# A change to a kernel

A Trainium2 kernel in Tile. Each change is traced through the code before it is run; then its result is given, and at the end why.

## The inputs

From the reference program:

~~~python
D_MODEL = 1024
BATCH = 1
SEQ = 256
DEPTH = 2
D_MIX = D_MODEL
S5_WIDTH = D_MIX // 4
S5_GROUP = 16
S5_NGROUPS = S5_WIDTH // S5_GROUP
S5_STATE = 64
SSD_WIDTH = (3 * D_MIX) // 8
SSD_HEADDIM = 64
SSD_HEADS = SSD_WIDTH // SSD_HEADDIM
SSD_NGROUPS = 2
SSD_STATE = 128
SSD_CHUNK = 128
GDN_WIDTH = D_MIX - S5_WIDTH - SSD_WIDTH
GDN_HEADDIM = 64
GDN_HEADS = GDN_WIDTH // GDN_HEADDIM
GDN_CHUNK = 64
CONV_K = 4
D_FF = 3584
N_EXPERTS = 8
TOP_K = 2
N_DENSE = (DEPTH + 1) // 2
N_MOE = DEPTH // 2
EPS = 1e-6
SSD_CONV_DIM = SSD_WIDTH + 2 * SSD_NGROUPS * SSD_STATE
GDN_CONV_DIM = 3 * GDN_WIDTH
IN_SIZES = (S5_WIDTH, SSD_WIDTH, SSD_CONV_DIM, SSD_HEADS, GDN_CONV_DIM, GDN_WIDTH, GDN_HEADS, GDN_HEADS)
D_IN_PROJ = sum(IN_SIZES)
IN_SPLITS = tuple(sum(IN_SIZES[:i + 1]) for i in range(len(IN_SIZES) - 1))
kernel_name = "hymba_s5_ssd_gdn_moe_trunk"
_first_inputs = setup_inputs
_narrow_inputs = setup_inputs
~~~

The reference program's inputs, by name, type and shape:

~~~text
x: float32 [1, 256, 1024]
norm_mix: float32 [2, 1024]
w_in: float32 [2, 1024, 3090]
w_out: float32 [2, 1024, 1024]
s5_a_re: float32 [2, 16, 64]
s5_a_im: float32 [2, 16, 64]
s5_b_re: float32 [2, 16, 64, 16]
s5_b_im: float32 [2, 16, 64, 16]
s5_c_re: float32 [2, 16, 16, 64]
s5_c_im: float32 [2, 16, 16, 64]
s5_d: float32 [2, 16, 16]
s5_log_step: float32 [2, 16]
s5_w_glu: float32 [2, 256, 256]
s5_norm: float32 [2, 256]
ssd_conv_w: float32 [2, 4, 896]
ssd_conv_b: float32 [2, 896]
ssd_dt_bias: float32 [2, 6]
ssd_a_log: float32 [2, 6]
ssd_d: float32 [2, 6]
ssd_norm: float32 [2, 384]
gdn_conv_w: float32 [2, 4, 1152]
gdn_a_log: float32 [2, 6]
gdn_dt_bias: float32 [2, 6]
gdn_norm: float32 [2, 64]
norm_ffn: float32 [2, 1024]
ff_w_gate: float32 [1, 1024, 3584]
ff_w_up: float32 [1, 1024, 3584]
ff_w_down: float32 [1, 3584, 1024]
moe_router: float32 [1, 1024, 8]
moe_w_gate: float32 [1, 8, 1024, 3584]
moe_w_up: float32 [1, 8, 1024, 3584]
moe_w_down: float32 [1, 8, 3584, 1024]
norm_final: float32 [1024]
~~~

## The kernel

This version passes the check below. Parts that the changes do not touch are left out, as marked.

~~~python
import math
from contextlib import ExitStack, contextmanager
import concourse.bass as bass
import concourse.tile as tile
from concourse import mybir
from concourse._compat import with_exitstack
F32 = mybir.dt.float32
F32R = mybir.dt.float32r
BF = mybir.dt.bfloat16
I32 = mybir.dt.int32
U8 = mybir.dt.uint8
AF = mybir.ActivationFunctionType
OP = mybir.AluOpType
AX = mybir.AxisListType
EPS = 1e-6
D = 1024
S = 256
# ... lines 18 to 35 left out
def tile_hymba_trunk(ctx: ExitStack, tc: tile.TileContext, p: dict, out: bass.AP):
    nc = tc.nc
    const = ctx.enter_context(tc.tile_pool(name="const", bufs=1))
# ... lines 39 to 41 left out
    cur = {}
    class act:
        @staticmethod
        def tile(shape, dt, **kw):
            return cur['p'].tile(shape, dt, **kw)
# ... lines 47 to 54 left out
    def using(pool):
        old = cur['p']
        cur['p'] = pool
        yield
        cur['p'] = old
    @contextmanager
    def stage_pool(name, words, bufs, side="left"):
# ... lines 62 to 68 left out
    V, A, G, T = nc.vector, nc.scalar, nc.gpsimd, nc.tensor
    def ps(tag, name, shape=(128, 512), dt=F32):
        return psum.tile(list(shape), dt, tag=tag, name=name, bufs={"P": 2, "S": 2, "G": 4}[tag])
    col_i = act.tile([128, 128], I32, name="col_i")
    G.iota(col_i, pattern=[[1, 128]], base=0, channel_multiplier=0)
    row_i = act.tile([128, 128], I32, name="row_i")
    G.iota(row_i, pattern=[[0, 128]], base=0, channel_multiplier=1)
    ident = const.tile([128, 128], F32, name="ident")
    V.tensor_tensor(out=ident, in0=col_i, in1=row_i, op=OP.is_equal)
# ... lines 78 to 81 left out
    V.tensor_tensor(out=up_inc, in0=col_i, in1=row_i, op=OP.is_ge)
    lo_str = const.tile([128, 128], F32, name="lo_str")
    V.tensor_tensor(out=lo_str, in0=col_i, in1=row_i, op=OP.is_lt)
    neg_bf = const.tile([128, 128], BF, name="neg_bf")
    V.tensor_scalar(out=neg_bf, in0=lo_str, scalar1=-1e30, scalar2=None, op0=OP.mult)
    iota_f = const.tile([128, 128], F32, name="iota_f")
    V.tensor_scalar(out=iota_f, in0=col_i, scalar1=1, scalar2=None, op0=OP.add)
# ... lines 89 to 95 left out
    V.tensor_tensor(out=xr_i, in0=col_i, in1=row_i, op=OP.bitwise_xor)
    up_str = act.tile([128, 128], I32, name="up_str")
    V.tensor_tensor(out=up_str, in0=col_i, in1=row_i, op=OP.is_gt)
# ... lines 99 to 103 left out
        V.tensor_scalar(out=t_i, in0=xr_i, scalar1=lv, scalar2=None, op0=OP.logical_shift_right)
        V.tensor_scalar(out=t_i, in0=t_i, scalar1=1, scalar2=None, op0=OP.is_equal)
        V.tensor_tensor(out=m, in0=t_i, in1=up_str, op=OP.mult)
        lmask[b] = m
    X = const.tile([128, 2, D], F32, name="X")
# ... lines 109 to 146 left out
        V.tensor_scalar(out=half2, in0=par2[:, :72], scalar1=0.5, scalar2=None, op0=OP.mult)
        columns(rows1, par1[:, 32:114], 82)
        V.tensor_scalar(out=half1[:, 32:112], in0=par1[:, 32:112], scalar1=0.5, scalar2=None, op0=OP.mult)
        V.tensor_scalar(out=half1[:, 112:114], in0=par1[:, 112:114], scalar1=4.0, scalar2=None, op0=OP.mult)
        V.tensor_tensor(out=wr, in0=wr, in1=bc(par1[:, 24:32], NE), op=OP.mult)
# ... lines 152 to 158 left out
    def load(src, k, n, more=None, parts=1):
        slot = cur['ring'][cur['pos'] % len(cur['ring'])]
# ... lines 161 to 172 left out
    def stage(src, on=V):
# ... lines 174 to 182 left out
        A.activation(out=h, in_=src, func=AF.Copy)
        on.tensor_tensor(out=l, in0=src, in1=h.bitcast(F32), op=OP.subtract)
# ... lines 185 to 187 left out
        T.matmul(o, lhsT=lh, rhs=rh, start=start, stop=False)
        T.matmul(o, lhsT=lh, rhs=rl, start=False, stop=False)
        T.matmul(o, lhsT=ll, rhs=rh, start=False, stop=stop)
# ... lines 191 to 193 left out
        V.tensor_scalar(out=y.bitcast(I32), in0=a.bitcast(I32), scalar1=-0.5, scalar2=float(0x5f3759df),
                        op0=OP.mult, op1=OP.add)
        for _ in range(3):
# ... lines 197 to 200 left out
    def exact_exp(o, x, t, q):
        MG = 12582912.0
        V.tensor_scalar(out=t, in0=x, scalar1=1.0 / math.log(2.0), scalar2=MG, op0=OP.mult, op1=OP.add)
        V.tensor_scalar(out=t, in0=t, scalar1=-MG, scalar2=-126.0, op0=OP.add, op1=OP.max)
        V.tensor_scalar(out=t, in0=t, scalar1=127.0, scalar2=None, op0=OP.min)
        c1 = 0.693359375
        V.scalar_tensor_tensor(out=q, in0=t, scalar=-c1, in1=x, op0=OP.mult, op1=OP.add)
        V.scalar_tensor_tensor(out=q, in0=t, scalar=c1 - math.log(2.0), in1=q, op0=OP.mult, op1=OP.add)
        V.tensor_scalar(out=q, in0=q, scalar1=-0.36, scalar2=0.36, op0=OP.max, op1=OP.min)
        V.tensor_scalar(out=o, in0=q, scalar1=1.0 / 40320, scalar2=None, op0=OP.mult)
        for c in (5040, 720, 120, 24, 6, 2, 1):
            V.scalar_tensor_tensor(out=o, in0=o, scalar=1.0 / c, in1=q, op0=OP.add, op1=OP.mult)
        V.tensor_scalar(out=t.bitcast(I32), in0=t, scalar1=127.0, scalar2=2.0 ** 23, op0=OP.add, op1=OP.mult)
        V.scalar_tensor_tensor(out=o, in0=o, scalar=1.0, in1=t, op0=OP.add, op1=OP.mult)
# ... lines 215 to 217 left out
            j = act.tile([128, 512], F32, name="sqj", bufs=1)
            A.activation(out=j, in_=X[:, n, f * 512:f * 512 + 512], func=AF.Square, accum_out=ss[:, f:f + 1])
        a = act.tile([128, 1], F32, name=f"ms{n}")
        V.tensor_tensor(out=a, in0=ss[:, 0:1], in1=ss[:, 1:2], op=OP.add)
        V.tensor_scalar(out=a, in0=a, scalar1=1.0 / D, scalar2=EPS, op0=OP.mult, op1=OP.add)
# ... lines 223 to 227 left out
                j = act.tile([128, 512], F32, name="sqj", bufs=1)
                A.activation(out=j, in_=X[:, n, f * 512:f * 512 + 512], func=AF.Square, accum_out=ss[:, n, f:f + 1])
        a = (pool or act).tile([128, 2], F32, name="msr")
        V.tensor_tensor(out=a, in0=ss[:, :, 0], in1=ss[:, :, 1], op=OP.add)
        V.tensor_scalar(out=a, in0=a, scalar1=1.0 / D, scalar2=EPS, op0=OP.mult, op1=OP.add)
        return a, rsqrt(a, [128, 2], "xr", pool)
    def along(r, pool):
        pb = ps("G", "prb")
# ... lines 236 to 238 left out
        A.activation(out=rB, in_=pb[:, 0:S], func=AF.Copy)
# ... lines 240 to 251 left out
                pt = ps("G", "pthT")
# ... lines 253 to 276 left out
    def s5_small():
# ... lines 278 to 281 left out
        are, aim = par3[:, 0:16], par3[:, 16:32]
# ... lines 283 to 288 left out
        V.tensor_tensor(out=ang, in0=aim, in1=stp, op=OP.mult)
        MG = 12582912.0
        V.tensor_scalar(out=tmp, in0=ang, scalar1=1.0 / (2 * math.pi), scalar2=MG, op0=OP.mult, op1=OP.add)
        V.tensor_scalar(out=tmp, in0=tmp, scalar1=-MG, scalar2=None, op0=OP.add)
        c1 = 6.28125
        c2 = 0.0019350051879882812
# ... lines 295 to 298 left out
        V.tensor_scalar(out=ang, in0=ang, scalar1=PI_, scalar2=-PI_, op0=OP.min, op1=OP.max)
        V.scalar_tensor_tensor(out=tmp2, in0=ang, scalar=-1.0, in1=ang, op0=OP.mult, op1=OP.max)
        V.tensor_scalar(out=tmp2, in0=tmp2, scalar1=-1.0, scalar2=math.pi / 2, op0=OP.mult, op1=OP.add)
        A.activation(out=sn, in_=ang, func=AF.Sin)
        A.activation(out=cs, in_=tmp2, func=AF.Sin)
        ex = t16("ex")
        V.tensor_tensor(out=ex, in0=are, in1=stp, op=OP.mult)
        exact_exp(mag, ex, t16("ext"), t16("exq"))
        V.tensor_tensor(out=s5m4, in0=mag, in1=mag, op=OP.mult)
        V.tensor_tensor(out=s5m4, in0=s5m4, in1=s5m4, op=OP.mult)
        V.memset(s5pre[:, 0, :], 1.0)
        V.memset(s5pim[:, 0, :], 0.0)
        V.tensor_tensor(out=s5pre[:, 1, :], in0=mag, in1=cs, op=OP.mult)
        V.tensor_tensor(out=s5pim[:, 1, :], in0=mag, in1=sn, op=OP.mult)
        V.tensor_tensor(out=den, in0=are, in1=are, op=OP.mult)
        V.tensor_tensor(out=tmp, in0=aim, in1=aim, op=OP.mult)
        V.tensor_tensor(out=den, in0=den, in1=tmp, op=OP.add)
        V.reciprocal(out=den, in_=den)
        fre, fim = s5f[:, 0, :], s5f[:, 1, :]
        V.scalar_tensor_tensor(out=fre, in0=s5pre[:, 1, :], scalar=-1.0, in1=are, op0=OP.add, op1=OP.mult)
        V.tensor_tensor(out=tmp, in0=s5pim[:, 1, :], in1=aim, op=OP.mult)
        V.tensor_tensor(out=fre, in0=fre, in1=tmp, op=OP.add)
        V.tensor_tensor(out=fre, in0=fre, in1=den, op=OP.mult)
# ... lines 322 to 340 left out
        prev = (cs, sn)
        for k in range(1, 8):
# ... lines 343 to 350 left out
            prev = (c, s)
    def s5_prep(l, keep, ET, EB, EC, tag="S"):
# ... lines 353 to 364 left out
        rs = keep.tile([128, 8, 64], F32, name="rs")
# ... lines 366 to 419 left out
        for q in range(2):
            for g in range(2):
                r_ = slice(64 * g, 64 * g + 64)
                A.activation(out=cm[r_, q, :, 1:5, 16 * g:16 * g + 16], in_=cd[r_, q], func=AF.Copy)
                A.activation(out=cm[r_, q, :, 0, 16 * g:16 * g + 16], in_=cT[r_, q], func=AF.Copy,
                             scale=1.0 if q == 0 else -1.0)
# ... lines 426 to 445 left out
    def conv(src, rB, wcols, bias, dst, half=True):
# ... lines 447 to 449 left out
        acc = act.tile([128, S], F32, name="cacc", tag="cacc", bufs=2)
# ... lines 451 to 474 left out
    def proj_tok(src, hT, n_cols, tag, more=None):
        pts = [ps(tag, f"ptok{n}") for n in range(2)]
        for k4 in range(2):
            raw = load(src[512 * k4:512 * k4 + 512, :], 4, n_cols,
                       None if more is None else more[512 * k4:512 * k4 + 512, :])
            for k2 in range(2):
                w3 = stage(raw[:, 2 * k2:2 * k2 + 2, :])
                for n in range(2):
                    for kk in range(2):
                        k = 4 * k4 + 2 * k2 + kk
                        mm3(pts[n][:, :n_cols], tuple(h[:, k, n * 128:n * 128 + 128] for h in hT),
                            tuple(w[:, kk, :] for w in w3), k == 0, k == 7)
        return pts
    @contextmanager
    def s5scope(l):
# ... lines 490 to 492 left out
        with scope(f"s5w{l}", "right") as keep:
            with scope("s5p", "right"):
                *_, w = s5_prep(l, keep, *[{'G': G, 'V': V}[x] for x in S5E])
# ... lines 496 to 503 left out
    def layer_mix(l, pm):
# ... lines 505 to 538 left out
        mark('gate', l)
# ... lines 540 to 542 left out
        for n in range(2):
# ... lines 544 to 546 left out
            A.activation(out=beta[:, n, :], in_=ptz[n][:, 384:390], func=AF.Tanh, scale=rhal[n])
            thz = act.tile([128, 384], F32, name="thz", tag="tz", bufs=1)
            A.activation(out=thz, in_=ptz[n][:, 0:384], func=AF.Tanh, scale=rhal[n])
# ... lines 550 to 554 left out
        for q in range(5):
            wdth = 256 if q < 4 else 128
            raw = load(win[:, C_QKV + 256 * q:C_QKV + 256 * q + wdth], 8, wdth)
            pp = ps("G", "pqkv")
            proj_ch(raw, hT, pp)
            for c in range(wdth // 128):
                ch = 2 * q + c
                conv(pp[:, c * 256:c * 256 + 256], rB, gcols(ch), None, qkv_dst[ch], not SIL[l])
# ... lines 563 to 569 left out
        A.activation(out=e_, in_=e_, func=AF.Exp, scale=-1.0)
# ... lines 571 to 623 left out
        with scope("late", "right"):
# ... lines 625 to 744 left out
            def gdn_out(n):
# ... lines 746 to 751 left out
                V.tensor_reduce(out=mo, in_=tq, axis=AX.X, op=OP.add)
# ... lines 753 to 763 left out
                A.activation(out=mh, in_=v3, func=AF.Identity, scale=half1[:, 112 + l:113 + l])
# ... lines 765 to 810 left out
            with using(pm):
# ... lines 812 to 819 left out
                for c0, wdth, ch0 in ((C_B, 256, 3), (C_C, 256, 5), (C_XS, 256, 0), (C_XS + 256, 128, 2)):
                    raw = load(win[:, c0:c0 + wdth], 8, wdth)
                    pp = ps("P", "pxbc")
                    proj_ch(raw, hT, pp)
                    for c in range(wdth // 128):
                        ch = ch0 + c
                        conv(pp[:, c * 256:c * 256 + 256], rB, scols(ch), half1[:, 88 + l * 7 + ch:89 + l * 7 + ch], dst[ch])
# ... lines 827 to 829 left out
                for n in range(2):
                    tz = act.tile([128, 384], F32, name="tz", tag="tz", bufs=1)
                    A.activation(out=tz, in_=ptz[n][:, 0:384], func=AF.Tanh, scale=rhal[n])
                    V.scalar_tensor_tensor(out=zs_[:, n, :], in0=tz, scalar=1.0, in1=ptz[n][:, 0:384], op0=OP.add, op1=OP.mult)
            with using(pm):
                hscope.__exit__(None, None, None)
            mark('s5p', l)
            with s5scope(l) as s5w:
                mark('s5c', l)
                with scope("s5x", "right") if l == 0 else using(x5):
                    UV = act.tile([128, 8, 64], F32, name="UV", tag="UV")
                    puv = ps("S", "puv")
                    for b in range(4):
                        for i in range(4):
                            T.matmul(puv.rearrange("p (c i j) -> p c i j", c=2, i=4)[32 * b:32 * b + 32, :, i, :],
                                     lhsT=ident[:, 32 * i:32 * i + 32], rhs=UC[:, :, b, :], start=True, stop=True,
                                     tile_position=(0, 32 * b))
# ... lines 847 to 851 left out
                    rc, rs_ = (s5w[x].rearrange("p t j -> p (t j)") for x in ('rc', 'rs'))
# ... lines 853 to 889 left out
                    A.activation(out=y2, in_=y2, func=AF.Tanh, scale=math.sqrt(2.0 / math.pi))
# ... lines 891 to 894 left out
                    for i in range(4):
                        for b in range(4):
                            T.matmul(pyc.rearrange("p (c b j) -> p c b j", c=2, b=4)[32 * i:32 * i + 32, :, b, :],
                                     lhsT=ident[:, 32 * b:32 * b + 32], rhs=g2[:, i::4, :], start=True, stop=True,
                                     tile_position=(0, 32 * i))
# ... lines 900 to 907 left out
                    A.activation(out=tg, in_=pgl, func=AF.Tanh, scale=0.25)
# ... lines 909 to 940 left out
            with scope("ssd"):
                xdt = [act.tile([128, 6, 64], F32, name=f"xdt{n}") for n in range(2)]
                xD = [act.tile([128, 6, 64], F32, name=f"xD{n}") for n in range(2)]
                for n in range(2):
                    px = ps("P", "px")
                    for j in range(3):
                        T.transpose(px[:, j * 128:j * 128 + 128], xT[:, j, n * 128:n * 128 + 128], ident)
                    px3 = px[:, 0:384].rearrange("p (h d) -> p h d", h=6)
# ... lines 949 to 986 left out
                ms = act.tile([128, 4], F32, name="ms")
                for n in range(2):
# ... lines 989 to 1002 left out
                    V.tensor_reduce(out=ms[:, 2 * n:2 * n + 2], in_=tq.rearrange("p (g h) d -> p g (h d)", g=2), axis=AX.X, op=OP.add)
                if raw_x:
                    ge = act.tile([128, 2], F32, name="ge")
                    V.tensor_scalar(out=ge, in0=xa, scalar1=4 * EPS, scalar2=None, op0=OP.mult)
                    V.scalar_tensor_tensor(out=ms.rearrange("p (n g) -> p n g", n=2), in0=ms.rearrange("p (n g) -> p n g", n=2),
                                           scalar=1.0 / 192, in1=bc(ge, 2), op0=OP.mult, op1=OP.add)
                else:
                    V.tensor_scalar(out=ms, in0=ms, scalar1=1.0 / 192, scalar2=4 * EPS, op0=OP.mult, op1=OP.add)
                fs = rsqrt(ms, [128, 4], "fs")
                for n in range(2):
# ... lines 1013 to 1017 left out
                    for j in range(3):
# ... lines 1019 to 1021 left out
                        A.activation(out=mh, in_=src, func=AF.Identity, scale=wc)
# ... lines 1023 to 1029 left out
        accs = [[ps("SP"[n], f"acc{n}{f}") for f in range(2)] for n in range(2)]
        staged = {}
        seq = tuple(range(8))
        raw = {}
        for i, k in enumerate(seq):
            if k not in raw:
                two = k + 1 < 8 and i + 1 < 8 and seq[i + 1] == k + 1
                r = load(wo[128 * k:128 * k + (256 if two else 128), :], 2 if two else 1, 1024)
                for j in range(1 + two):
                    raw[k + j] = r[:, j:j + 1, :]
            staged[k] = stage(raw[k])
            if i < 5:
                order = [(k, n, f) for n in range(2) for f in range(2)]
            elif i == 7:
                order = [(kk, n, f) for n in range(2) for f in range(2) for kk in seq[5:]] if FF[0] else \
                    [(kk, n, f) for n in range(2) for kk in seq[5:] for f in range(2)]
            else:
                continue
            for kk, n, f in order:
                mx = (m5h[:, kk], m5l[:, kk]) if kk < 2 else [(mixs if kk < 5 else mixg)[:, q, (kk - 2) % 3] for q in range(2)]
                mm3(accs[n][f], tuple(m[:, n * 128:n * 128 + 128] for m in mx),
                    tuple(w[:, 0, f * 512:f * 512 + 512] for w in staged[kk]), kk == seq[0], kk == seq[7])
        mark('xadd', l)
        for n in range(2):
            for f in range(2):
                xs = X[:, n, f * 512:f * 512 + 512]
                V.tensor_tensor(out=xs, in0=xs, in1=accs[n][f], op=OP.add)
        mark(None, l)
    def ffn_dense(hT, pt, beside):
        wg, wu, wd = p['ff_w_gate'][0], p['ff_w_up'][0], p['ff_w_down'][0]
        accs = [[ps("PS"[n], f"acc{n}{f}") for f in range(2)] for n in range(2)]
        for m in range(7):
            gh = act.tile([128, 4, S], F32R, name="gh", bufs=2)
            glo = act.tile([128, 4, S], F32R, name="glo", bufs=2)
            for hf in range(2):
                pg, pu = ps("G", "pfg"), ps("G", "pfu")
                pgu = [(pp, load(w[:, m * 512 + hf * 256:m * 512 + hf * 256 + 256], 8, 256)) for pp, w in ((pg, wg), (pu, wu))]
                if FF[2] and m + hf == 0:
                    w3s = [stage(w, on=on) for (_, w), on in zip(pgu, ({0: (V, V), 1: (V, G), 2: (G, G), 3: (G, V)}[FF[3]]))]
                    for q, c, kh in ((0, 0, 0), (1, 0, 0), (0, 0, 1), (0, 1, 0), (0, 1, 1), (1, 0, 1), (1, 1, 0), (1, 1, 1)):
                        for k in range(4 * kh, 4 * kh + 4):
                            mm3(pgu[q][0][:, 256 * c:256 * c + 256], tuple(w[:, k, c * 128:c * 128 + 128] for w in w3s[q]),
                                tuple(h[:, k, :] for h in hT), k == 0, k == 7)
                else:
                    for pp, w in pgu:
                        proj_ch(w, hT, pp)
                if m + hf == 0:
                    with tc.high_priority(offset=FF[5]):
                        with using(pt):
                            _, r = rows_rstd()
# ... lines 1080 to 1085 left out
                hh = gh[:, hf * 2:hf * 2 + 2, :].rearrange("p c s -> p (c s)")
                hl = glo[:, hf * 2:hf * 2 + 2, :].rearrange("p c s -> p (c s)")
# ... lines 1088 to 1092 left out
            for c2 in range(2):
                w3.append(stage(load(wd[m * 512 + c2 * 256:m * 512 + c2 * 256 + 256, :], 2, 1024)))
                if m < 6:
                    order = [(c2 * 2 + cc, n, f) for cc in range(2) for n in range(2) for f in range(2)]
                elif FF[1]:
                    order = [(c, n, f) for n in range(2) for f in range(2) for c in range(4)] if c2 else ()
                else:
                    order = [(c, n, f) for n in range(2) for c in range(4) for f in range(2)] if c2 else ()
# ... lines 1101 to 1104 left out
        for n in range(2):
            for f in range(2):
                xs = X[:, n, f * 512:f * 512 + 512]
                V.scalar_tensor_tensor(out=xs, in0=accs[n][f], scalar=r[:, n:n + 1], in1=xs, op0=OP.mult, op1=OP.add)
    def route(cw, rk, cnt, r):
        caps = act.tile([1, 8], F32, name="caps")
        G.memset(caps, 16.0)
        for e in range(NE):
            if len(GROUPS[e]) > 1:
                G.memset(caps[:, e:e + 1], float(sum(n for _, n in GROUPS[e])))
# ... lines 1115 to 1117 left out
        for n in range(2):
            xT = act.tile([128, 2, 4, 128], F32, name="xT", bufs=2)
            for k4 in range(2):
                pt = ps("G", "ptxT")
                for kk in range(4):
                    k = k4 * 4 + kk
                    T.transpose(pt[:, kk * 128:kk * 128 + 128], X[:, n, k * 128:k * 128 + 128], ident)
                o = xT[:, k4].rearrange("p k s -> p (k s)")
                if k4:
# ... lines 1127 to 1131 left out
        with ExitStack() as st:
            if MO:
                st.enter_context(tc.issue_after(la.ins)), st.enter_context(tc.issue_after(lv.ins))
            _, rr = rows_rstd()
# ... lines 1136 to 1148 left out
        V.tensor_reduce(out=ng, in_=gt, axis=AX.X, op=OP.add)
# ... lines 1150 to 1160 left out
        def rest():
# ... lines 1162 to 1167 left out
            V.tensor_reduce(out=cnt[:, 8:9], in_=over, axis=AX.X, op=OP.max)
# ... lines 1169 to 1175 left out
            V.tensor_reduce(out=den, in_=cw, axis=AX.X, op=OP.add)
            V.reciprocal(out=den, in_=den)
            V.tensor_tensor(out=den, in0=den, in1=r, op=OP.mult)
            V.tensor_tensor(out=cw, in0=cw, in1=bc(den, 8), op=OP.mult)
        return rest
    FEW = 32
# ... lines 1182 to 1191 stand in the diff
        c_ = sum(PLACE[k_][1] for k_ in PLACE)
        for e_, f_ in batch_:
            PLACE[e_, f_] = (sum(v_[1] for v_ in PLACE.values()), dict(GROUPS[e_])[f_])
        BOUNDS.append((c_, sum(v_[1] for v_ in PLACE.values())))
    NCOL = BOUNDS[-1][1]
# ... lines 1197 to 1208 stand in the diff
            slot = cur['ring'][cur['pos'] % len(cur['ring'])]
            cur['pos'] += 1
            v = slot[:, :2048].rearrange("p (k n) -> p k n", k=2)
            src = wd[e][256 * i:256 * i + 256, :].rearrange("(p k) n -> p k n", k=2)
            if e == STEPS[-1][0] and i > 11:
                for k in range(2):
                    nc.sync.dma_start(v[:, k], src[:, k])
# ... lines 1216 to 1231 stand in the diff
        cw = act.tile([128, 2, 8], F32, name="cw")
        rk = act.tile([128, 2, 8], F32, name="rkk")
        cnt = act.tile([1, 10], I32, name="cnt")
        r = act.tile([128, 2], F32, name="r")
        RS = {k: i for i, k in enumerate(PLACE)}
        rsl = act.tile([128, len(RS) + 1], F32, name="rsl")
        G.memset(rsl, 1.0)
        cws = rsl[:, len(RS):]
        xs = act.tile([128, 8, NCOL - 128], F32, name="xs")
        xw = act.tile([128, 8, 256], F32R, name="xw")
        def one_hot(dst, n, e, first, on=G):
            io = iota_f[:, :n].unsqueeze(1).to_broadcast([128, dst.shape[2] // n, n])
            for i in range(2):
# ... lines 1245 to 1252 stand in the diff
            for n in range(2):
                T.transpose(pt[:, n * 128:n * 128 + 128], oh[:, n, :], ident)
            A.activation(out=ot.rearrange("p n s -> p (n s)"), in_=pt, func=AF.Copy)
            return ot
        def rows(e, first=0):
            o, n = PLACE[e, first]
            if n == 128:
# ... lines 1260 to 1268 stand in the diff
            def step(k):
# ... lines 1270 to 1278 stand in the diff
                    A.activation(out=hi, in_=px[:, :128], func=AF.Identity, scale=w)
                    V.scalar_tensor_tensor(out=lo, in0=px[:, :128], scalar=w, in1=hi.bitcast(F32), op0=OP.mult, op1=OP.subtract)
                    c += 128
                o = c - 128 * (c > PLACE[7, 0][0])
                A.activation(out=xs[:, k, o:o + c1 - c], in_=px[:, c - c0:], func=AF.Identity, scale=w)
            return [lambda k=k: step(k) for k in range(8)]
        def slot_scale(o, oh, r=r.unsqueeze(2)):
            m, k = o.shape[0], oh.shape[2]
            pr = ps("G", "prs", (128, 1))[:m]
            for i in range(0, m, k):
                for n in range(2):
# ... lines 1290 to 1302 stand in the diff
                one_hot(od, PLACE[e, first][1], e, first)
# ... lines 1304 to 1335 stand in the diff
                            T.matmul(pgu[q], lhsT=xw[:, k, xo:xo + 128], rhs=part[:, kk],
                                     start=k == 0 and xo == 0 and part is h, stop=k == 7 and part is l)
            def split_down(acc, h2, w, c2, m):
                for cc in range(2):
                    c = c2 * 2 + cc
                    h, l = (x[:, 0] for x in staged(w[:, cc:cc + 1]))
                    for part, q in ((h, 0), (h, 1), (l, 0)):
                        for f in range(2):
                            T.matmul(acc[f], lhsT=h2[:, q, c * 128:c * 128 + 128], rhs=part[:, f * 512:f * 512 + 512],
                                     start=m + c + q == 0 and part is h, stop=m == 6 and c == 3 and part is l)
            def turn_split(sg):
                pt = ps("G", "pmt")
                for c in range(4):
                    T.transpose(pt[:, c * 128:c * 128 + 128], of_block(sg, c), ident)
                h = act.tile([128, 2, 512], F32R, name="ht", tag="y", bufs=3)
# ... lines 1351 to 1365 stand in the diff
                A.activation(out=sg, in_=pgu[0], func=AF.Silu, scale=rs)
                V.tensor_tensor(out=sg, in0=sg, in1=pgu[1], op=OP.mult)
                return sg
# ... lines 1369 to 1375 left out
            def gated(pt, n, tag):
                v = pt[:, 0:8 * n].rearrange("p (c q s) -> p c q s", c=4, q=2)
                h = act.tile([128, 4, n], F32, name="hs", tag=tag)
                A.activation(out=h, in_=v[:, :, 0], func=AF.Silu)
                V.tensor_tensor(out=h, in0=h, in1=v[:, :, 1], op=OP.mult)
                return h
            def turn_half(g, tag):
                pt = ps("G", "pmts")
# ... lines 1384 to 1399 stand in the diff
                    for f in range(2):
                        T.matmul(acc[f], lhsT=h[:, c], rhs=w[:, cc, f * 512:f * 512 + 512], start=m == 0 and c == 0, stop=m == 6 and c == 3)
            def half_down(acc, h, w, c2, m):
                for cc in range(2):
                    c = c2 * 2 + cc
                    for f in range(2):
                        T.matmul(acc[64 * f:64 * f + 64], lhsT=h[:, c, :], rhs=w[:, cc, f * 512:f * 512 + 512],
                                 start=m == 0 and c == 0, stop=m == 6 and c == 3, tile_position=(0, 64 * f), skip_group_check=True)
            def few_down(acc, h, w, c2, m):
                for j in range(4):
                    f, cc = j // 2, j % 2
                    T.matmul(acc[32 * j:32 * j + 32], lhsT=h[:, c2 * 2 + cc, :], rhs=w[:, cc, f * 512:f * 512 + 512],
                             start=m + c2 == 0, stop=m == 6 and c2 == 1, tile_position=(0, 32 * j), skip_group_check=True)
            def put(e, pz, n, f):
                xs = X[:, n, f * 512:f * 512 + 512]
                V.scalar_tensor_tensor(out=xs, in0=pz, scalar=cw[:, n, e:e + 1], in1=xs, op0=OP.mult, op1=OP.add)
            def split(acc, by=None):
                y = act.tile([128, 2, 512], F32R, name="y", tag="y", bufs=3)
                if by is None:
                    A.activation(out=y[:, 0], in_=acc, func=AF.Copy)
                    V.tensor_tensor(out=y[:, 1], in0=acc, in1=y[:, 0].bitcast(F32), op=OP.subtract)
                else:
                    A.activation(out=y[:, 0], in_=acc, func=AF.Identity, scale=by)
                    V.scalar_tensor_tensor(out=y[:, 1], in0=acc, scalar=by, in1=y[:, 0].bitcast(F32), op0=OP.mult, op1=OP.subtract)
                return y
            def final(src, wF):
# ... lines 1426 to 1432 stand in the diff
                V.tensor_scalar(out=a, in0=a, scalar1=1.0 / D, scalar2=EPS, op0=OP.mult, op1=OP.add)
                q = rsqrt(a, [128, 2], "xr")
                for n in range(2):
                    o = act.tile([128, D], F32, name="of", tag="y", bufs=3)
# ... lines 1437 to 1440 left out
            pzs, ots = {}, {}
# ... lines 1442 to 1449 left out
            def put_back(e, wide, halves):
                hy = [(split(a), ot) for a, ot in halves]
                def half(f, yw):
                    for n in range(2):
                        pz = ps("G", "psc")
                        of = [(wide[1][:, n, :], yw[:, q]) for q in range(2)] if wide else []
                        of += [x for y, ot in hy for x in parts_of(y, ot, n, f)]
                        for j, (o, y) in enumerate(of):
                            T.matmul(pz, lhsT=o, rhs=y, start=j == 0, stop=j == len(of) - 1)
# ... lines 1459 to 1463 left out
            def put_wide(e, acc, ot):
                for f in range(2):
                    y = split(acc[f])
                    for n in range(2):
                        pz = ps("G", "psc")
                        for q in range(2):
                            T.matmul(pz, lhsT=ot[:, n, :], rhs=y[:, q], start=q == 0, stop=q == 1)
# ... lines 1471 to 1500 stand in the diff
                                for f in range(2):
# ... lines 1502 to 1545 stand in the diff
                        pzs[n, f] = ps("G", "psc")
                        T.matmul(pzs[n, f], lhsT=ident, rhs=X[:, n, f * 512:f * 512 + 512], start=True, stop=False)
                down(*prev)
# ... lines 1549 to 1555 stand in the diff
                    if m < 7:
                        pp = [[ps("G", "pmg") for q in range(2)] for t in range(nt)]
                        for k2 in range(4):
                            w = take()
                            for t in range(nt):
                                wide_up(pp[t], tiles[t][0], w, k2)
                        sgs = [gate(pp[t], tiles[t][2], f'gs{t}') for t in range(nt)]
                    if m > 0:
                        for c2 in range(2):
                            w = take()
                            for t in range(nt):
                                wide_down(acc[t], hts[t], w, c2, m - 1)
                    if m < 7:
                        hts = [turn(sg) for sg in sgs]
                for t in range(nt):
                    put_wide(e, acc[t], tiles[t][1])
            def general(x0, xt):
                V.tensor_copy(x0, X)
                for e in range(NE):
                    first = more(e, 128, xt[0], x0, 0)
                    n_tok = nc.values_load(cnt[0:1, e:e + 1], min_val=0, max_val=S)
                    with tc.If(n_tok > 128) as c:
                        expert(e, [first, more(e, 128, xt[1], x0)])
                    with c.Else():
                        expert(e, [first])
                final(lambda n, f: X[:, n, f * 512:f * 512 + 512], norm_weight())
            over = nc.values_load(cnt[0:1, 8:9], min_val=0, max_val=S)
            at = cur['pos']
# ... lines 1584 to 1587 left out
            with c.Else():
                cur['ring'], cur['pos'] = ring, at
# ... lines 1590 to 1593 left out
    for l in range(2):
        with scope(f"mix{l}") as pm:
            layer_mix(l, pm)
        if l == 0:
# ... lines 1598 to 1600 left out
            with stage_pool("stgf", 2048, 2, "right"), scope("ffn") as pm, scope("ffnT", "right") as pt:
# ... lines 1602 to 1604 left out
                with scope("s5p", "right") as p5:
                    cur['p'] = pm
                    prep = s5_prep(1, kp, G, G, G, "G")
                    def step():
                        with using(p5):
# ... lines 1610 to 1643 left out
~~~

## The check

Each version is built for the chip and then run in the instruction-level simulator with its race detector on. The run must end, and the outputs must be finite and agree with the reference within bounds. A version can fail by a data race, a semaphore race, a deadlock, NaN or inf, wrong values, a read of memory that it has not written, or a refusal by the build. The simulator fills memory that was never written with NaN and refuses most reads of bytes that still belong to an earlier tile. Tile gives a tile its slot at its first write; tiles of one tag take their slots in the order in which the code first writes them, while other ready work may be reordered; a deadlock over slots is found when the kernel is built.

## Change 1, to the kernel above

~~~diff
--- before.py
+++ after.py
@@ -1182,10 +1182,12 @@
     GROUPS = {e: [(0, 64)] for e in (2, 3, 4, 5, 6)}
     GROUPS.update({e: [(0, 64), (64, FEW)] for e in (0, 1)})
     GROUPS[7] = [(0, 128), (128, FEW)]
-    BESIDE = [(e, m) for e in (3, 4, 5) for m in range(7)]
-    STEPS = [(2, 0), (2, 1), (2, 2), (0, 0), (0, 1), (2, 3), (0, 2), (0, 3), (2, 4), (0, 4), (2, 5), (0, 5), (2, 6), (0, 6)]
-    STEPS += [x for m in range(7) for x in BESIDE[3 * m:3 * m + 1] + [(7, m)] + BESIDE[3 * m + 1:3 * m + 3]]
-    STEPS += [(1, 0), (6, 0), (1, 1), (6, 1), (1, 2), (1, 3), (6, 2), (1, 4), (6, 3), (1, 5), (6, 4), (1, 6), (6, 5), (6, 6)]
+    TWO = [(0, 1), (2, 3), (4, 5), (6,)]
+    BESIDE = [(e, ms) for e in (3, 4, 5) for ms in TWO]
+    STEPS = [(e, ms) for ms in TWO for e in (2, 0)]
+    for i_, x_ in enumerate(BESIDE):
+        STEPS += [x_] + [(7, (m_,)) for m_, at_ in enumerate((0, 1, 2, 4, 5, 6, 8)) if at_ == i_]
+    STEPS += [((1, 6)[j_ == '6'], TWO[i_]) for j_, i_ in zip('16161166', (0, 0, 1, 1, 2, 3, 2, 3))]
     BATCHES = [[(2, 0)], [(7, 0), (7, 128), (0, 0), (0, 64)], [(3, 0), (4, 0), (5, 0), (6, 0), (1, 0), (1, 64)]]
     PLACE, BOUNDS = {}, []
     for batch_ in BATCHES:
@@ -1197,12 +1199,13 @@
     def moe(ring):
         wg, wu, wd = p['moe_w_gate'][0], p['moe_w_up'][0], p['moe_w_down'][0]
         cur['ring'], cur['pos'] = ring, 0
-        def load_up(e, m, k2):
+        def load_up(e, ms, j):
             slot = cur['ring'][cur['pos'] % len(cur['ring'])]
             cur['pos'] += 1
-            v = slot[:, :2048].rearrange("p (k n) -> p k n", k=4)
+            two = len(ms)
+            v = slot[:, :2048].rearrange("p (q k n) -> p q k n", q=2, n=512 * two)
             for q, w in enumerate((wg, wu)):
-                nc.sync.dma_start(v[:, 2 * q:2 * q + 2], w[e][256 * k2:256 * k2 + 256, m * 512:m * 512 + 512]
+                nc.sync.dma_start(v[:, q], w[e][256 // two * j:256 // two * (j + 1), ms[0] * 512:ms[0] * 512 + 512 * two]
                                   .rearrange("(k p) n -> p k n", p=128))
             return v
         def load_down(e, i):
@@ -1216,16 +1219,13 @@
             else:
                 nc.sync.dma_start(v, src)
             return v
-        def ups(e, m):
-            return [lambda k2=k2: load_up(e, m, k2) for k2 in range(4)]
-        def downs(e, m):
-            return [lambda i=i: load_down(e, i) for i in (2 * m, 2 * m + 1)]
         def w_loads(steps):
-            out, prev = [], None
-            for x in steps:
-                out += ups(*x) + (downs(*prev) if prev else [])
-                prev = x
-            return out + downs(*prev)
+            out, prev = [], []
+            for e, ms in list(steps) + [(0, ())]:
+                out += [lambda e=e, ms=ms, j=j: load_up(e, ms, j) for j in range(4 * len(ms))]
+                out += prev
+                prev = [lambda e=e, i=i: load_down(e, i) for m in ms for i in (2 * m, 2 * m + 1)]
+            return out
         def of_block(g, c):
             return g[:, 256 * (c // 2) + c % 2:256 * (c // 2) + 256:2]
         wcol = par1[:, 24:32]
@@ -1245,8 +1245,9 @@
                 on.tensor_scalar(out=dst[:, i].rearrange("p (r n) -> p r n", n=n), in0=io, scalar1=rk[:, i, e:e + 1],
                                 scalar2=-float(first), op0=OP.subtract, op1=OP.is_equal)
         def gather(px, k, oh, src):
-            for n in range(2):
-                T.matmul(px, lhsT=src[:, n, k * 128:k * 128 + 128], rhs=oh[:, n, :], start=n == 0, stop=n == 1)
+            for i, x in enumerate(src):
+                for n in range(2):
+                    T.matmul(px, lhsT=x[:, n, k * 128:k * 128 + 128], rhs=oh[:, n, :], start=i + n == 0, stop=i + n == len(src))
         def turned(oh, **kw):
             ot = act.tile([128, 2, 128], F32R, name="ohT", **kw)
             pt = ps("G", "ptoh", (128, 256))
@@ -1260,9 +1261,11 @@
                 return xw
             o -= 128 * (o > PLACE[7, 0][0])
             return xs[:, :, o:o + n]
-        def take_in(b, on=G, **kw):
+        def take_in(b, on=G, parts=None, **kw):
             c0, c1 = BOUNDS[b]
-            oh = act.tile([128, 2, c1 - c0], F32, name="oh", **kw)
+            oh = act.tile([128, 2, c1 - c0], F32R if parts else F32, name="oh", **kw)
+            src = [X]
+            oh32 = oh.bitcast(F32) if parts else oh
             for e, first in BATCHES[b]:
                 o, n = PLACE[e, first]
                 one_hot(oh[:, :, o - c0:o - c0 + n], n, e, first, on)
@@ -1270,9 +1273,11 @@
                 if k == 7:
                     for e, first in BATCHES[b]:
                         o, n = PLACE[e, first]
-                        slot_scale(rsl[:max(64, n), RS[e, first]:RS[e, first] + 1], oh[:, :, o - c0:o - c0 + n])
+                        slot_scale(rsl[:max(64, n), RS[e, first]:RS[e, first] + 1], oh32[:, :, o - c0:o - c0 + n])
                 px = ps("G", "pxe")[:, :c1 - c0]
-                gather(px, k, oh, X)
+                if parts and k % 4 == 0:
+                    src[:] = parts(k)
+                gather(px, k % 4 if parts else k, oh, src)
                 c, w = c0, wcol[:, k:k + 1]
                 if BATCHES[b][0] == (7, 0):
                     hi, lo = xw[:, k, :128], xw[:, k, 128:]
@@ -1290,13 +1295,15 @@
                     T.matmul(pr[i:i + k], lhsT=oh[:, n], rhs=r[:, n], start=n == 0, stop=n == 1,
                              **(dict(tile_position=(0, i), skip_group_check=True) if k < m else {}))
             A.activation(out=o, in_=pr, func=AF.Copy)
+        pmoe = cur['p']
+        def with_moe(f):
+            with using(pmoe):
+                return f()
         with scope("nrm"):
             ready = [f() for f in w_loads(STEPS)[:len(ring)]]
             rest = route(cw, rk, cnt, r)
-            todo = take_in(0, V)
+            first = with_moe(lambda: take_in(0, V))
             rest()
-            for f in todo:
-                f()
         with scope("experts"):
             def back(e, first=0):
                 od = act.tile([128, 2, 128], F32, name="od", tag="t2_c", bufs=2)
@@ -1304,32 +1311,35 @@
                 def rest():
                     if e == STEPS[-1][0]:
                         slot_scale(cws, od, cw[:, :, e:e + 1])
-                    ots[e, first] = turned(od, tag="ohT", bufs=5)
+                    ots[e, first] = turned(od, tag="ohT", bufs=4)
                 return rest
             def more(e, n, x, x0, first=128):
                 oh = act.tile([128, 2, 128], F32, name="ohm", tag="t2_c", bufs=2)
                 one_hot(oh, n, e, first)
                 for k in range(8):
                     px = ps("G", "pxm", (128, n))
-                    gather(px, k, oh[:, :, :n], x0)
+                    gather(px, k, oh[:, :, :n], [x0])
                     A.activation(out=x[:, k], in_=px, func=AF.Identity, scale=wcol[:, k:k + 1])
                 rs = act.tile([128, 1], F32, name="rs", tag="rs", bufs=2)
                 slot_scale(rs, oh)
-                return x, turned(oh, tag="ohT", bufs=5), rs
+                return x, turned(oh, tag="ohT", bufs=4), rs
             def wide_up(pgu, x, w, k2):
                 for q in range(2):
                     for kk in range(2):
                         k = 2 * k2 + kk
-                        T.matmul(pgu[q], lhsT=x[:, k], rhs=w[:, 2 * q + kk, :], start=k == 0, stop=k == 7)
+                        T.matmul(pgu[q], lhsT=x[:, k], rhs=w[:, q, kk], start=k == 0, stop=k == 7)
             def staged(src):
                 h, l = (act.tile([128, 1024], F32R, name=t, tag=t, bufs=3).rearrange("p (k n) -> p k n", k=src.shape[1])
                         for t in ("his", "los"))
                 A.activation(out=h, in_=src, func=AF.Copy)
                 V.tensor_tensor(out=l, in0=src, in1=h.bitcast(F32), op=OP.subtract)
                 return h, l
+            def split_x(k):
+                h, l = staged(X[:, :, 128 * k:128 * k + 512])
+                return [h, l]
             def split_up(pgu, w, k2):
                 for q in range(2):
-                    h, l = staged(w[:, 2 * q:2 * q + 2])
+                    h, l = staged(w[:, q])
                     for part, xo in ((h, 0), (h, 128), (l, 0)):
                         for kk in range(2):
                             k = 2 * k2 + kk
@@ -1351,15 +1361,13 @@
                 A.activation(out=h[:, 0], in_=pt, func=AF.Copy)
                 V.tensor_tensor(out=h[:, 1], in0=pt, in1=h[:, 0].bitcast(F32), op=OP.subtract)
                 return h
-            def half_up(pp, x, w, k2):
-                for kk in range(2):
-                    k = 2 * k2 + kk
-                    for q in range(2):
-                        T.matmul(pp[64 * q:64 * q + 64], lhsT=x[:, k, :], rhs=w[:, 2 * q + kk, :], start=k == 0, stop=k == 7,
-                                 tile_position=(0, 64 * q), skip_group_check=True)
+            def half_up(pp, x, w, k):
+                for q in range(2):
+                    T.matmul(pp[64 * q:64 * q + 64], lhsT=x[:, k, :], rhs=w[q], start=k == 0, stop=k == 7,
+                             tile_position=(0, 64 * q), skip_group_check=True)
             def few_up(pp, x, w, k2):
                 for j in range(4):
-                    T.matmul(pp[32 * j:32 * j + 32], lhsT=x[:, 2 * k2 + j % 2, :], rhs=w[:, j, :], start=k2 == 0, stop=k2 == 3,
+                    T.matmul(pp[32 * j:32 * j + 32], lhsT=x[:, 2 * k2 + j % 2, :], rhs=w[j % 2][j // 2], start=k2 == 0, stop=k2 == 3,
                              tile_position=(0, 32 * j), skip_group_check=True)
             def gate(pgu, rs, tag):
                 sg = act.tile([128, 512], F32, name="sg", tag=tag)
@@ -1384,16 +1392,16 @@
                 for c in range(4):
                     T.transpose(pt[:, c * 128:c * 128 + 128], of_block(g, c), ident)
                 return gated(pt, 64, tag)
-            def turn_few(g):
+            def turn_few(g, tag):
                 pt = ps("G", "pmtf")
                 for c in range(4):
                     T.transpose(pt[:, c * 128:c * 128 + 128], of_block(g, c), ident)
                 v = pt.rearrange("p (c q j s) -> p (c q) j s", c=4, q=2, j=2)
-                t = act.tile([128, 8 * FEW], F32, name="tf", tag="tf")
+                t = g[:, :8 * FEW]
                 V.tensor_copy(t.rearrange("p (c s) -> p c s", s=FEW), v[:, :, 0])
                 V.tensor_tensor(out=t.rearrange("p (c s) -> p c s", s=FEW), in0=t.rearrange("p (c s) -> p c s", s=FEW),
                                 in1=v[:, :, 1], op=OP.add)
-                return gated(t, FEW, "hf")
+                return gated(t, FEW, tag)
             def wide_down(acc, h, w, c2, m):
                 for cc in range(2):
                     c = c2 * 2 + cc
@@ -1426,7 +1434,7 @@
                 ss = act.tile([128, 2, 2], F32, name="ssf")
                 for n in range(2):
                     for f in range(2):
-                        j = act.tile([128, 512], F32, name="sqj", tag="gsf")
+                        j = act.tile([128, 512], F32, name="sqj", tag="gf0")
                         A.activation(out=j, in_=src(n, f), func=AF.Square, accum_out=ss[:, n, f:f + 1])
                 a = ss[:, :, 0]
                 V.tensor_tensor(out=a, in0=a, in1=ss[:, :, 1], op=OP.add)
@@ -1471,30 +1479,30 @@
                         put(e, pz, n, f)
             def stream(ready):
                 acc, prev, late, turns = {}, None, [], {}
-                two, one = (take_in(b, tag="y", bufs=3) for b in (1, 2))
-                todo = [lambda i=i: [f() for f in two[i:i + 2]] for i in range(0, 8, 2)] + one
+                for f in first:
+                    f()
+                todo = [take_in(b, parts=split_x, tag="y", bufs=3) for b in (1, 2)]
+                todo = [todo[0]] + [todo[1][i:i + 3] for i in (0, 3, 6)]
                 loads = w_loads(STEPS)[len(ready):]
                 ready = list(ready)
                 def take():
                     return ready.pop(0) if ready else loads.pop(0)()
-                def gap():
-                    if todo:
-                        todo.pop(0)()
-                def down(e, m, hs):
+                def down(e, ms, hs):
                     split_ = GROUPS[e][0][1] == 128
-                    if m == 0:
+                    if ms[0] == 0:
                         acc[e] = [ps("P", "macc")] if len(GROUPS[e]) > 1 else [ps("S", "macc")]
                         if split_:
                             acc[e] = [acc[e] + [ps("P", "macc")]]
                         if len(GROUPS[e]) > 1:
                             acc[e].append(ps("PS"[split_], "maccf"))
-                    w = [take(), take()]
-                    for c2 in range(2):
-                        (split_down if split_ else half_down)(acc[e][0], hs[0], w[c2], c2, m)
-                    if len(hs) > 1:
+                    for m, h in zip(ms, hs):
+                        w = [take(), take()]
                         for c2 in range(2):
-                            few_down(acc[e][1], hs[1], w[c2], c2, m)
-                    if (e, m) == STEPS[-1]:
+                            (split_down if split_ else half_down)(acc[e][0], h[0], w[c2], c2, m)
+                        if len(h) > 1:
+                            for c2 in range(2):
+                                few_down(acc[e][1], h[1], w[c2], c2, m)
+                    if (e, ms) == STEPS[-1]:
                         y = split(acc[e][0], cws)
                         for n in range(2):
                             for q in range(2):
@@ -1502,44 +1510,72 @@
                                     o, v = parts_of(y, ots[e, 0], n, f)[q]
                                     T.matmul(pzs[n, f], lhsT=o, rhs=v, start=False, stop=q == 1)
                         final(lambda n, f: pzs[n, f], cur['wF'])
-                    elif m == 6:
+                    elif ms[-1] == 6:
                         assert not todo
-                        of = [(a, ots[e, first]) for a, (first, _) in zip(acc[e], GROUPS[e])]
+                        of = [(a, ots[e, f]) for a, (f, _) in zip(acc[e], GROUPS[e])]
                         late.extend(put_back(e, of[0], of[1:]) if split_ else put_back(e, None, of))
-                for e, m in STEPS:
+                def up(e, ms):
                     split_, few = GROUPS[e][0][1] == 128, len(GROUPS[e]) > 1
-                    rs = [rsl[:, RS[e, first]:RS[e, first] + 1] for first, _ in GROUPS[e]]
-                    pgu = [ps("G", "pmg") for _ in range(1 + split_)]
-                    pgf = ps("G", "pmf") if few else None
+                    rs = [rsl[:, RS[e, f]:RS[e, f] + 1] for f, _ in GROUPS[e]]
+                    pgu = [ps("G", "pmg") for _ in range(1 + split_) for _ in ms]
+                    pgf = [ps("G", "pmf") for _ in ms] if few else None
                     for k4 in range(2):
-                        w = [take(), take()]
-                        for k2 in range(2):
+                        for k2 in (2 * k4, 2 * k4 + 1):
+                            if len(ms) == 2:
+                                w2 = [take(), take()]
+                                w = [[[v[:, q, 0, 512 * i:512 * i + 512] for q in range(2)] for v in w2] for i in range(2)]
+                            else:
+                                v = take()
+                                w = [[[v[:, q, kk] for q in range(2)] for kk in range(2)]]
+                            wf = w if len(ms) == 2 else wf + w if k2 % 2 else w
                             if split_:
-                                split_up(pgu, w[k2], 2 * k4 + k2)
+                                split_up(pgu, v, k2)
                             else:
-                                half_up(pgu[0], rows(e, 0), w[k2], 2 * k4 + k2)
+                                for kk in range(2):
+                                    for i in range(len(ms)):
+                                        half_up(pgu[i], rows(e, 0), w[i][kk], 2 * k2 + kk)
+                            if few and (len(ms) == 2 or k2 % 2):
+                                for i, x in enumerate(wf):
+                                    if len(ms) == 2:
+                                        few_up(pgf[i], rows(e, GROUPS[e][1][0]), x, k2)
+                                    else:
+                                        few_up(pgf[0], rows(e, GROUPS[e][1][0]), x, k2 - 1 + i)
+                    out = []
+                    for i in range(len(ms)):
+                        if split_:
+                            g = gate(pgu, rs[0], "gs0")
+                        else:
+                            g = act.tile([128, 512], F32, name="gs", tag=f"gs{i}")
+                            A.activation(out=g, in_=pgu[i], func=AF.Identity, scale=rs[0])
+                        gf = None
                         if few:
-                            for k2 in range(2):
-                                few_up(pgf, rows(e, GROUPS[e][1][0]), w[k2], 2 * k4 + k2)
-                        if late:
-                            late.pop(0)()
-                    if split_:
-                        g = gate(pgu, rs[0], "gs0")
-                    else:
-                        g = act.tile([128, 512], F32, name="gs", tag="gs0")
-                        A.activation(out=g, in_=pgu[0], func=AF.Identity, scale=rs[0])
-                    if few:
-                        gf = act.tile([128, 512], F32, name="gs", tag="gsf")
-                        V.tensor_scalar(out=gf, in0=pgf, scalar1=rs[1], scalar2=None, op0=OP.mult)
-                    gap()
+                            gf = act.tile([128, 512], F32, name="gs", tag=f"gf{i}")
+                            V.tensor_scalar(out=gf, in0=pgf[i], scalar1=rs[1], scalar2=None, op0=OP.mult)
+                        out.append((g, gf))
+                    return out
+                for e, ms in STEPS:
+                    gs = up(e, ms)
                     if prev:
+                        n_late = len(late)
                         down(*prev)
-                    gap()
+                        for f in late[:n_late]:
+                            f()
+                        del late[:n_late]
+                    if todo:
+                        for f in todo.pop(0):
+                            f()
                     if e in turns:
                         turns.pop(e)()
-                    if 2 <= m < 2 + len(GROUPS[e]):
-                        turns[e] = back(e, GROUPS[e][m - 2][0])
-                    prev = (e, m, [turn_split(g) if split_ else turn_half(g, "hs0")] + ([turn_few(gf)] if few else []))
+                    at = ms[0] // (1 if e == 7 else 2) - 1
+                    if 0 <= at < len(GROUPS[e]):
+                        turns[e] = back(e, GROUPS[e][at][0])
+                    hs = []
+                    for i, (g, gf) in enumerate(gs):
+                        hs.append([turn_split(g) if GROUPS[e][0][1] == 128 else turn_half(g, f"hs{i}")])
+                        if gf is not None:
+                            hs[-1].append(turn_few(gf, f"hf{i}"))
+                    prev = (e, ms, hs)
+                assert not late
                 cur['wF'] = norm_weight()
                 for n in range(2):
                     for f in range(2):
@@ -1549,7 +1585,7 @@
             def expert(e, tiles):
                 nt = len(tiles)
                 acc = [[ps("PS"[t], f"macc{t}{f}") for f in range(2)] for t in range(nt)]
-                rest = w_loads([(e, m) for m in range(7)])
+                rest = w_loads([(e, (m,)) for m in range(7)])
                 def take():
                     return rest.pop(0)()
                 for m in range(8):
~~~

### Trace

1. The diff, in its order.
   - STEPS become (e, ms) with ms from TWO, or (m,) for expert 7.
   - `load_up` views a slot as (q k n). `w_loads` emits 4*len(ms) up loads, then the previous downs.
   - `gather` takes a list of sources. `take_in` may use F32R one-hots (tag y) and `oh32`.
   - The batch 0 one-hot moves to pool `pmoe`, and its gathers move into `stream`.
   - ohT drops from 5 to 4 buffers.
   - `wide_up`, `split_up`, `half_up` and `few_up` are re-indexed, and `split_x` is new.
   - `turn_few` reuses g. Tags gf0/gf1, gs1, hs1, hf0/hf1 replace gsf, tf and hf.
   - `stream` is rebuilt as `up`, `down`, batched `late`, `todo` and `turns`. `expert` passes (m,).

2. Load geometry. For two=2, n=1024 and 2048 = 2*1*1024, so k=1. Rows are 128*j to 128*(j+1) for j 0..7, columns ms[0]*512 to +1024; both sides are [128,1,1024]. For (6,): k=2, rows 256*j, columns 3072..3584, the end of D_FF 3584. In bounds.

3. Do takes match loads? `up` takes 2 per k2 for a pair (8 in all) and 1 per k2 for a single (4). `down` takes two per m. `w_loads` gives 8 or 4 ups, then previous downs in m order, and the sentinel `(0, ())` emits the last downs. First trip: 8 ups of (2,(0,1)), no downs. Second: 8 ups of (0,(0,1)), then loads 0,1,2,3 of expert 2. Last: 4 ups of (6,(6,)), downs 8..11 of (6,(4,5)), then 12,13. They agree. `expert` takes 4 ups, then 2 downs of m-1, also in agreement.

4. Weight indices. A pair gives w[i][kk][q] = v_kk[:, q, 0, 512i:], with v_kk holding contraction rows 128*(2*k2+kk). `half_up` uses x[:, 2*k2+kk]: matches. `few_up` uses kk=j%2, q=j//2, the old j=2q+kk. A single gathers `wf` over two k2 and calls with k2-1+i, giving 0,1 then 2,3; start at 0 and stop at 3 each occur once. Could the even slot be overwritten before the few matmul? Two slots are held at once, as the earlier code also held two, and Tile orders the DMA after its readers. `split_up` receives v[:, q] of [128,2,512]: `staged` gets 1024 elements. Closes.

5. STEPS coverage. Steps 0..7 alternate experts 2 and 0. BESIDE has 12 entries, and 7's seven m follow entries 0,1,2,4,5,6,8. The tail is 1T0, 6T0, 1T1, 6T1, 1T2, 1T3, 6T2, 6T3. Every expert covers 0..6 ascending and the last is (6,(6,)), so `(e, ms) == STEPS[-1]` holds there.

6. Who writes xs and rsl before the reads? `first` runs at the head of `stream`, including k==7's scale for expert 2. todo[0] (batch 1) runs at the end of step 0, before expert 0 in step 1. Batch 2 runs in chunks of 3,3,2 after steps 1,2,3; its first user is step 8. X is first changed by expert 2's put in the iteration of step 8. `assert not todo` is met in step 7 with todo empty.

7. F32R gathers. `split_x(0)` and `split_x(4)` stage X columns 0..511 and 512..1023; k%4 indexes them. With two sources, i+n runs 0,1,1,2: start once, stop at len(src)=2. With one: 0,1. Both operands are produced as F32R. A one-hot is exact, and high plus low retains X closely. Could his/los run short of slots between chunks? k=3 in the second chunk reads the tile from k=0; only expert 7 otherwise uses `staged`, from step 9. `oh32` is an fp32 view of bytes written by `one_hot`. Closes.

8. PSUM. Tag G: a pair with few needs 2 pgu + 2 pgf = 4, exactly 4 buffers; `up` allocates no other G bank before all are scaled out. Later psc, pxe and pmts tiles follow those readers. Tag S: 2's acc is split in step 7's `down`, 3 takes one in step 9, 7 one in step 10, 4 after 3 has been split. Tag P: 0's two are split in step 8, 7's two start in step 10; 1's start after 7's late work. The wide split lines are left out, but both immediate and deferred splitting end by iteration (5,T2), before expert 1. The Trainium skill's PSUM page says first_mm clears the bank on the written quadrants; the 64- and 32-row groups sit in disjoint quadrants, so they do not clear each other.

9. Tag y, 3 buffers. oh1 and oh2 are dead after step 3. Expert 2's y is written in step 7, 0's two in step 8 before 2's late work reads: three live, no fourth first write. Then 2's late work runs, and ht of (7,(0,)) comes at the end of step 9 after 0's late work. In iteration (5,T1), ht6 is consumed in `down` before the new y. Expert 1's two ys are written in iteration (6,T2) and used in (6,T3). No cycle; `assert not late` holds because the last iteration drains them and `down` of (6,(4,5)) adds none.

10. ohT, 4 buffers: creation order 2, 0a, 0b, 3, 7a, 7b, 4, 5, 1a, 1b, 6. At (7,(3,)), 7b joins 7a; 3's late work ran in that iteration before `turns`. The most alive at once is three. For t2_c (2 buffers): od6 and 1b coexist, 1a having been popped first. 7a's is popped at m=2 before 7b's is written. All ots exist before their put_back: 0b is turned at (0,T3), whose `down` is next iteration.

11. `turn_few` writes g[:, :256] only after four transposes read g into PSUM; Tile orders that write-after-read, and `gated` reads t afterwards. gs0, gf0, hs0 have their readers before the next first write: hs is read in `down`, ahead of the new `turn_half`. In `final`, sqj with tag gf0 is the same [128,512] size.

12. Scope of `first`: `with_moe` places oh in the outer pool, so it survives the nrm scope; `keep` used from inside "s5p" shows the same nesting. No assignment in `stream` makes `first` local; its one use there is `for f in first`. The general path never needs it.

13. Space: gf1 +2048 B, hs1 +1024, second hf +512, oh +512; tf -1024, ohT -1024: about +2 KiB per partition. gs1 already existed in `expert`. The total cannot be formed.

14. Forecast: no fault appears in the traced lines. The riskiest new access is the batch 2 gather reading a staged half of X across step boundaries; its slots are not short, because expert 7, the other user of his/los, begins at step 9. Remaining risk lies in SBUF space and the unseen `put_back` lines. A pass is expected.

Verdict before the run: it passes the check (chance of passing: 79 in 100).

### Result

The version passed the check.

## Why change 1 passed

A near version deadlocked:

~~~text
DeadlockException: Deadlock detected!
Tile tf_16489 (needed by I-16490, InstTensorCopy from kernel.py::1401) is waiting for a slot of tag 't2_c' of pool 'experts' (bufs=2); all of that tag's slots are held by od_16304, od_16473.
If the tiles on a line above must be live at the same time, raise bufs= for their tag or give some of them another tag.
  line 1675, in kernel: with _tile.TileContext(nc, schedule_with_timeline_sim=True) as tc:
~~~

From that version to this one:

~~~diff
--- before.py
+++ after.py
@@ -1188,5 +1188,5 @@
     for i_, x_ in enumerate(BESIDE):
         STEPS += [x_] + [(7, (m_,)) for m_, at_ in enumerate((0, 1, 2, 4, 5, 6, 8)) if at_ == i_]
-    STEPS += [(e, ms) for ms in TWO for e in (1, 6)]
+    STEPS += [((1, 6)[j_ == '6'], TWO[i_]) for j_, i_ in zip('16161166', (0, 0, 1, 1, 2, 3, 2, 3))]
     BATCHES = [[(2, 0)], [(7, 0), (7, 128), (0, 0), (0, 64)], [(3, 0), (4, 0), (5, 0), (6, 0), (1, 0), (1, 64)]]
     PLACE, BOUNDS = {}, []
@@ -1398,5 +1398,5 @@
                     T.transpose(pt[:, c * 128:c * 128 + 128], of_block(g, c), ident)
                 v = pt.rearrange("p (c q j s) -> p (c q) j s", c=4, q=2, j=2)
-                t = act.tile([128, 8 * FEW], F32, name="tf", tag="t2_c", bufs=2)
+                t = g[:, :8 * FEW]
                 V.tensor_copy(t.rearrange("p (c s) -> p c s", s=FEW), v[:, :, 0])
                 V.tensor_tensor(out=t.rearrange("p (c s) -> p c s", s=FEW), in0=t.rearrange("p (c s) -> p c s", s=FEW),
@@ -1576,4 +1576,5 @@
                             hs[-1].append(turn_few(gf, f"hf{i}"))
                     prev = (e, ms, hs)
+                assert not late
                 cur['wF'] = norm_weight()
                 for n in range(2):
~~~

The tag that the message names is `t2_c`, bufs=2. `back` writes `od` there, and its reader `turned` runs only when `turns.pop(e)()` comes at that expert's next step. In step 2, (2,(2,3)) writes the first `od`. In step 3, (0,(2,3)) writes the second, and the first is released only in step 4. Later in step 3, `turn_few` runs for expert 0.

In the near version it asked for a third slot of `t2_c` for `tf`. The message shows exactly that: `tf_16489` waits while `od_16304` and `od_16473` hold both slots. It does not name the experts; by code order they are likely 2 and 0. The release stands behind PE work that needs the blocked write, in the order that `manual_schedule` fixes, so Tile finds the deadlock while building. Here `t = g[:, :8 * FEW]` needs no slot, and `g` is already transposed into PSUM before it is overwritten. Tile orders that write after the read.

The new tail order and `assert not late` guard another place. With the old tail, `down` of (1,(6,)) would run in the last iteration, after `n_late` was taken. Any deferred part of `put_back` would then stay in `late`, and that part of expert 1's output would be lost (not run). Now (6,(4,5)) runs that `down`, and (6,(6,)) drains it.

On a chip. No chip run of this version is shown, and a pass in the simulator leaves that open.

The trace in hindsight. The forecast was right. Steps 10 and 11 decided it, by counting `t2_c` and finding that `turn_few` reuses `g`; step 9 closed `late`. For `t2_c`, step 10 names only one pair that is live together, the late one, `od` of 6 and 1b. The pair of 2 and 0a fills both slots earlier, at step 3, and is where the near version likely stopped. Step 8 leaned on the left-out body of `put_back`, and step 13 left the space total open; the pass settles both for the build and the simulator. Step 12 argued the pool nesting partly by likeness to `keep`, which the pass also bears out.

To carry over. When steps are reordered or merged and a tile's reader is deferred to a later step, count the tiles of its tag that are live at every step, including temporaries sharing that tag, and check that the last deferred list is drained before the loop ends.
